# Rework of the last expert item and the output tail: column-half down projection, new placement table, split sums and stores

A Trainium2 kernel in raw Bass, reviewed for correctness before it was run.

## The reference

~~~python
import jax, jax.numpy as jnp
from jax import lax
import numpy as np
D_MODEL = 1024
BATCH = 1
SEQ = 512
DEPTH = 1
HEAD_DIM = 64
SWA_Q_HEADS = 8
SWA_KV_HEADS = 2
SWA_WINDOW = 128
FOX_HEADS = 8
BLOCK = 128
ROPE_THETA = 10000.0
N_EXPERTS = 32
TOP_K = 4
D_FF_EXPERT = D_MODEL
SWIGLU_LIMIT = 7.0
SWIGLU_ALPHA = 1.702
EPS = 1e-6
NEG = -1e30
ATTN_SCALE = HEAD_DIM ** -0.5
SWA_Q_W = SWA_Q_HEADS * HEAD_DIM
SWA_KV_W = SWA_KV_HEADS * HEAD_DIM
FOX_W = FOX_HEADS * HEAD_DIM
IN_SPLITS = (SWA_Q_W, SWA_KV_W, SWA_KV_W, FOX_W, FOX_W, FOX_W, FOX_HEADS, 2 * D_MODEL)
IN_W = SWA_Q_W + 2 * SWA_KV_W + 3 * FOX_W + FOX_HEADS + 2 * D_MODEL
kernel_name = "hybrid_swa_sink_fox_moe_block"
def rms_norm(x, g):
    xf = x.astype(jnp.float32)
    y = xf * lax.rsqrt(jnp.mean(xf * xf, axis=-1, keepdims=True) + EPS)
    return (y * g.astype(jnp.float32)).astype(x.dtype)
def rope(x, positions):
    half = HEAD_DIM // 2
    inv = ROPE_THETA ** (-jnp.arange(half, dtype=jnp.float32) / half)
    ang = positions.astype(jnp.float32)[..., None] * inv
    cos = jnp.cos(ang)[:, :, None, :]
    sin = jnp.sin(ang)[:, :, None, :]
    xf = x.astype(jnp.float32)
    x1, x2 = xf[..., :half], xf[..., half:]
    return jnp.concatenate([x1 * cos - x2 * sin, x2 * cos + x1 * sin], axis=-1).astype(x.dtype)
def split_cols(p):
    idx, acc = [], 0
    for w in IN_SPLITS[:-1]:
        acc += w
        idx.append(acc)
    return jnp.split(p, idx, axis=-1)
def swa_sink_attention(q, k, v, sinks):
    B, S = q.shape[0], q.shape[1]
    nb = S // BLOCK
    G = SWA_Q_HEADS // SWA_KV_HEADS
    qb = q.reshape(B, nb, BLOCK, SWA_KV_HEADS, G, HEAD_DIM)
    kb = k.reshape(B, nb, BLOCK, SWA_KV_HEADS, HEAD_DIM)
    vb = v.reshape(B, nb, BLOCK, SWA_KV_HEADS, HEAD_DIM)
    def with_prev(t):
        prev = jnp.pad(t[:, :-1], ((0, 0), (1, 0), (0, 0), (0, 0), (0, 0)))
        return jnp.concatenate([prev, t], axis=2)
    kk, vv = with_prev(kb), with_prev(vb)
    s = jnp.einsum('bnqhgd,bnkhd->bnhgqk', qb, kk).astype(jnp.float32) * ATTN_SCALE
    qi = jnp.arange(BLOCK)[:, None]
    kj = jnp.arange(2 * BLOCK)[None, :]
    delta = qi + BLOCK - kj
    blk = jnp.arange(nb)[:, None, None]
    valid = (delta >= 0) & (delta < SWA_WINDOW) & (blk * BLOCK + kj - BLOCK >= 0)
    s = jnp.where(valid[None, :, None, None], s, NEG)
    sink = sinks.astype(jnp.float32).reshape(1, 1, SWA_KV_HEADS, G, 1, 1)
    m = jnp.maximum(jnp.max(s, axis=-1, keepdims=True), sink)
    p = jnp.exp(s - m)
    p = p / (jnp.sum(p, axis=-1, keepdims=True) + jnp.exp(sink - m))
    o = jnp.einsum('bnhgqk,bnkhd->bnqhgd', p.astype(v.dtype), vv)
    return o.reshape(B, S, SWA_Q_W)
def forgetting_attention(q, k, v, log_f):
    B, S = q.shape[0], q.shape[1]
    nb = S // BLOCK
    c = jnp.cumsum(log_f, axis=1).transpose(0, 2, 1)
    qb = q.reshape(B, nb, BLOCK, FOX_HEADS, HEAD_DIM).transpose(1, 0, 2, 3, 4)
    cq = c.reshape(B, FOX_HEADS, nb, BLOCK).transpose(2, 0, 1, 3)
    k_pos = jnp.arange(S)
    def block(args):
        q_blk, c_blk, n = args
        s = jnp.einsum('bqhd,bkhd->bhqk', q_blk, k).astype(jnp.float32) * ATTN_SCALE
        s = s + c_blk[..., None] - c[:, :, None, :]
        q_pos = n * BLOCK + jnp.arange(BLOCK)
        s = jnp.where((k_pos[None, :] <= q_pos[:, None])[None, None], s, NEG)
        p = jax.nn.softmax(s, axis=-1).astype(v.dtype)
        return jnp.einsum('bhqk,bkhd->bqhd', p, v)
    o = lax.map(block, (qb, cq, jnp.arange(nb)))
    return o.transpose(1, 0, 2, 3, 4).reshape(B, S, FOX_W)
def moe_ffn(h, w_router, b_router, w_gate_up, b_gate_up, w_down, b_down):
    B, S, D = h.shape
    N = B * S
    t = h.reshape(N, D)
    logits = (t @ w_router).astype(jnp.float32) + b_router.astype(jnp.float32)
    top_val, top_idx = lax.top_k(logits, TOP_K)
    gate = jax.nn.softmax(top_val, axis=-1)
    e_flat = top_idx.reshape(-1).astype(jnp.int32)
    tok_flat = jnp.repeat(jnp.arange(N, dtype=jnp.int32), TOP_K)
    w_flat = gate.reshape(-1)
    order = jnp.argsort(e_flat)
    e_sorted = e_flat[order]
    counts = jnp.zeros((N_EXPERTS,), jnp.int32).at[e_flat].add(1)
    padded = (counts + BLOCK - 1) // BLOCK * BLOCK
    pad_end = jnp.cumsum(padded)
    pad_start = pad_end - padded
    grp_start = jnp.cumsum(counts) - counts
    rank = jnp.arange(N * TOP_K, dtype=jnp.int32) - grp_start[e_sorted]
    dest = pad_start[e_sorted] + rank
    cap = N * TOP_K + N_EXPERTS * BLOCK
    n_blk = cap // BLOCK
    row_tok = jnp.full((cap,), N, jnp.int32).at[dest].set(tok_flat[order])
    row_w = jnp.zeros((cap,), jnp.float32).at[dest].set(w_flat[order])
    blk_expert = jnp.minimum(jnp.searchsorted(pad_end, jnp.arange(n_blk, dtype=jnp.int32) * BLOCK, side='right'),
                             N_EXPERTS - 1).astype(jnp.int32)
    t_pad = jnp.concatenate([t, jnp.zeros((1, D), t.dtype)], axis=0)
    xin = t_pad[row_tok].reshape(n_blk, BLOCK, D)
    def expert_block(args):
        xb, e = args
        gu = xb @ w_gate_up[e] + b_gate_up[e]
        g, u = gu[:, :D_FF_EXPERT], gu[:, D_FF_EXPERT:]
        g = jnp.minimum(g, SWIGLU_LIMIT)
        u = jnp.clip(u, -SWIGLU_LIMIT, SWIGLU_LIMIT)
        a = (u + 1.0) * (g * jax.nn.sigmoid(SWIGLU_ALPHA * g))
        return a @ w_down[e] + b_down[e]
    yb = lax.map(expert_block, (xin, blk_expert)).reshape(cap, D)
    y = jax.ops.segment_sum(yb * row_w[:, None].astype(yb.dtype), row_tok, num_segments=N + 1)[:N]
    return y.reshape(B, S, D)
def hybrid_layer(x, positions, norm1_g, w_in, b_forget, b_gate, q_norm_swa, k_norm_swa, sinks,
                 q_norm_fox, k_norm_fox, w_o_swa, w_o_fox, w_out, norm2_g, w_router, b_router,
                 w_gate_up, b_gate_up, w_down, b_down):
    B, S, D = x.shape
    h = rms_norm(x, norm1_g)
    proj = h @ w_in
    qa, ka, va, qf, kf, vf, fl, gl = split_cols(proj)
    qa = rope(rms_norm(qa.reshape(B, S, SWA_Q_HEADS, HEAD_DIM), q_norm_swa), positions)
    ka = rope(rms_norm(ka.reshape(B, S, SWA_KV_HEADS, HEAD_DIM), k_norm_swa), positions)
    va = va.reshape(B, S, SWA_KV_HEADS, HEAD_DIM)
    out_a = swa_sink_attention(qa, ka, va, sinks)
    qf = rms_norm(qf.reshape(B, S, FOX_HEADS, HEAD_DIM), q_norm_fox)
    kf = rms_norm(kf.reshape(B, S, FOX_HEADS, HEAD_DIM), k_norm_fox)
    vf = vf.reshape(B, S, FOX_HEADS, HEAD_DIM)
    log_f = jax.nn.log_sigmoid((fl + b_forget).astype(jnp.float32))
    out_b = forgetting_attention(qf, kf, vf, log_f)
    gates = jax.nn.sigmoid(gl + b_gate)
    g_a, g_b = gates[..., :D_MODEL], gates[..., D_MODEL:]
    merged = g_a * (out_a @ w_o_swa) + g_b * (out_b @ w_o_fox)
    x = x + merged @ w_out
    h2 = rms_norm(x, norm2_g)
    return x + moe_ffn(h2, w_router, b_router, w_gate_up, b_gate_up, w_down, b_down)
def setup_inputs(seed: int = 0) -> dict:
    key = jax.random.key(seed)
    ks = jax.random.split(key, 24)
    f32 = jnp.float32
    def nrm(k, shape, scale):
        return jax.random.normal(k, shape, f32) * scale
    L = DEPTH
    return {
        "x": nrm(ks[0], (BATCH, SEQ, D_MODEL), 1.0),
        "positions": (jnp.arange(SEQ, dtype=jnp.int32)[None, :]
                      + jax.random.randint(ks[1], (BATCH, 1), 0, 4096, dtype=jnp.int32)),
        "norm1_g": 1.0 + nrm(ks[2], (L, D_MODEL), 0.02),
        "w_in": nrm(ks[3], (L, D_MODEL, IN_W), D_MODEL ** -0.5),
        "b_forget": 3.0 + nrm(ks[4], (L, FOX_HEADS), 0.5),
        "b_gate": nrm(ks[5], (L, 2 * D_MODEL), 0.02),
        "q_norm_swa": 1.0 + nrm(ks[6], (L, HEAD_DIM), 0.02),
        "k_norm_swa": 1.0 + nrm(ks[7], (L, HEAD_DIM), 0.02),
        "sinks": nrm(ks[8], (L, SWA_Q_HEADS), 0.5),
        "q_norm_fox": 1.0 + nrm(ks[9], (L, HEAD_DIM), 0.02),
        "k_norm_fox": 1.0 + nrm(ks[10], (L, HEAD_DIM), 0.02),
        "w_o_swa": nrm(ks[11], (L, SWA_Q_W, D_MODEL), SWA_Q_W ** -0.5),
        "w_o_fox": nrm(ks[12], (L, FOX_W, D_MODEL), FOX_W ** -0.5),
        "w_out": nrm(ks[13], (L, D_MODEL, D_MODEL), D_MODEL ** -0.5),
        "norm2_g": 1.0 + nrm(ks[14], (L, D_MODEL), 0.02),
        "w_router": nrm(ks[15], (L, D_MODEL, N_EXPERTS), D_MODEL ** -0.5),
        "b_router": nrm(ks[16], (L, N_EXPERTS), 0.01),
        "w_gate_up": nrm(ks[17], (L, N_EXPERTS, D_MODEL, 2 * D_FF_EXPERT), D_MODEL ** -0.5),
        "b_gate_up": nrm(ks[18], (L, N_EXPERTS, 2 * D_FF_EXPERT), 0.01),
        "w_down": nrm(ks[19], (L, N_EXPERTS, D_FF_EXPERT, D_MODEL), D_FF_EXPERT ** -0.5),
        "b_down": nrm(ks[20], (L, N_EXPERTS, D_MODEL), 0.01),
    }
def reference(x, positions, norm1_g, w_in, b_forget, b_gate, q_norm_swa, k_norm_swa, sinks,
              q_norm_fox, k_norm_fox, w_o_swa, w_o_fox, w_out, norm2_g, w_router, b_router,
              w_gate_up, b_gate_up, w_down, b_down):
    for l in range(DEPTH):
        x = hybrid_layer(x, positions, norm1_g[l], w_in[l], b_forget[l], b_gate[l],
                         q_norm_swa[l], k_norm_swa[l], sinks[l], q_norm_fox[l], k_norm_fox[l],
                         w_o_swa[l], w_o_fox[l], w_out[l], norm2_g[l], w_router[l], b_router[l],
                         w_gate_up[l], b_gate_up[l], w_down[l], b_down[l])
    return x
_drawn_inputs = setup_inputs
def setup_inputs(seed=0):
    import zlib
    import numpy as np
    out = dict(_drawn_inputs(seed))
    spreads = {}
    factors = {'b_gate': 4.408,
     'q_norm_swa': 3.457,
     'k_norm_swa': 3.969,
     'sinks': 31.057,
     'k_norm_fox': 3.563,
     'b_gate_up': 8.0,
     'b_down': 8.0}
    for name, (base, spread) in spreads.items():
        noise = np.random.default_rng([zlib.crc32(name.encode()), seed]).standard_normal(out[name].shape)
        drawn = base * np.exp(spread * noise) if base else spread * noise
        out[name] = __import__('jax').numpy.asarray(drawn.astype(out[name].dtype))
    for name, factor in factors.items():
        out[name] = (out[name] * factor).astype(out[name].dtype)
    return out
~~~

## The kernel before

This version passed the check below.

Parts that the change does not touch are left out, as marked.

~~~python
from contextlib import ExitStack
import numpy as np
import concourse.bass as bass
from concourse import mybir
F32 = mybir.dt.float32
F32R = mybir.dt.float32r
BF16 = mybir.dt.bfloat16
I32 = mybir.dt.int32
ALU = mybir.AluOpType
ACT = mybir.ActivationFunctionType
AX = mybir.AxisListType
P = 128
HD = 64
ROPE_THETA = 10000.0
TOP_K = 4
LIMIT = 7.0
ALPHA = 1.702
EPS = 1e-6
NEG = -1e30
SCALE = HD ** -0.5
GW = 256
GROUP = 32
N_GROUPS = 3
SLOTS = GROUP * N_GROUPS
MAGIC = 12582912.0
TWO_PI = 2.0 * np.pi
# ... lines 27 to 34 left out
def hybrid_block(nc, x, positions, norm1_g, w_in, b_forget, b_gate, q_norm_swa, k_norm_swa, sinks,
                 q_norm_fox, k_norm_fox, w_o_swa, w_o_fox, w_out, norm2_g, w_router, b_router,
                 w_gate_up, b_gate_up, w_down, b_down, out):
    T, D = x.shape[1:]
    NB, KD = T // P, D // P
    HF = b_forget.shape[1]
    HQ = sinks.shape[1]
    QW, FW = HQ * HD, HF * HD
    KV = (w_in.shape[2] - QW - 3 * FW - HF - 2 * D) // (2 * HD)
    KVW = KV * HD
    QKV = QW + 2 * KVW + 3 * FW
    E, F = w_gate_up.shape[1], w_down.shape[2]
    F2 = 2 * F
    assert (NB, KD, HQ, HF, KV, E, F, QKV) == (4, 8, 8, 8, 2, 32, 1024, 2304)
    KA, VA, QF = QW, QW + KVW, QW + 2 * KVW
    KF, VF = QF + FW, QF + 2 * FW
    FL, GATE = QKV, QKV + HF
    SWA_H, FOX_H = HQ + KV, 2 * HF
    N_QKV, N_GATE, N_O, N_OUT = QKV // GW, 2 * D // GW, D // GW, D // GW
    N_WIDE = N_QKV // 2
    QKV_OUT = N_WIDE + N_QKV % 2
    KH = KD // 2
    G_GATE, G_O = N_QKV, N_QKV + N_GATE
    G_OUT = G_O + N_O
    G_END = G_OUT + N_OUT
    SMALL, N_SMALL = 2 * GROUP, E // 2
    MAX_EXTRA = T * TOP_K // SMALL - 1
    LEVELS = -(-T // SMALL) - 1
    ITEMS = 2 * E + 2
    PAIRS = E // 2 - 1
    MAX_PAIRS = PAIRS + -(-MAX_EXTRA // 2)
# ... lines 66 to 70 left out
    with ExitStack() as ctx:
        base = (nc.sbuf_base + 63) // 64 * 64
        class Region:
# ... lines 74 to 82 left out
            def put(self, name, shape, dt=F32):
# ... lines 84 to 88 left out
                return t
        def in_place_of(old, name, shape, dt=F32):
            return nc.alloc_sbuf_tensor_at(name, shape, dt, offset=Region.offset[old])
        K = 1024
# ... lines 93 to 162 left out
        HN = SWA_H + FOX_H
# ... lines 164 to 262 left out
        at_place = r2.put("at_place", [E, E])
        big_col = r2.put("big_col", [E, 1])
        big_row = r2.put("big_row", [P, E])
        past = r2.put("past", [1, E // 2])
        pairs_f = r2.put("pairs_f", [1, 1])
        sel_f = r2.put("sel_f", [P, NB, SLOTS])
        assert r2.at <= y_end
        r2.rewind(28 * K)
        assert r2.end == work.start
        dn_odd1 = nc.alloc_sbuf_tensor_at("dn_odd1", [P, 4 * D], F32, offset=r2.at)
        r1.rewind()
        dn_odd0 = r1.put("dn_odd0", [P, 4 * D])
        act_gu = r1.put("act_gu", [P, 2 * KD, SLOTS])
        act_g, act_u = act_gu[:, 0:KD, :], act_gu[:, KD:, :]
        act_s = r1.put("act_s", [P, KD, SLOTS])
        gate_all = r1.put("gate_all", [P, ITEMS, 2])
        xT_odd = r1.put("xT_odd", [P, KD, 2 * GROUP])
        ps = ctx.enter_context(nc.psum_tensor("ps", [P, 8, 512], F32))
        SUM_STEPS = (1, 3, 5, 6)
        SUM_BANKS = slice(6, 8)
        LAST_BANKS = (slice(0, 2), slice(2, 4), slice(6, 8), slice(4, 6))
        BIAS_BANKS = (4, 5, 6, 7)
        xT_a = ps[:, 6, 0:5 * SLOTS].rearrange("p (k s) -> p k s", k=5)
        xT_b = ps[:, 7, 0:3 * SLOTS].rearrange("p (k s) -> p k s", k=3)
        list_v = ps[:, 3, 0:10].rearrange("p (a n) -> p a n", a=2)
        cnt_col, order_row, big_ps = ps[0:E, 4, 64:65], ps[0:1, 0, 0:E], ps[:, 0, E:2 * E]
        extra_ps = ps[:, 3, 128:128 + 3 * E].rearrange("p (a x) -> p a x", a=3)
        h2_dram = nc.dram_tensor("h2_dram", (T, D), F32, kind="Internal").ap()
        x_v = x[0].rearrange("(c p) d -> p c d", p=P)
        w_in_v = w_in[0].rearrange("(k p) n -> p k n", p=P)
        w_oa_v = w_o_swa[0].rearrange("(k p) n -> p k n", p=P)
        w_ob_v = w_o_fox[0].rearrange("(k p) n -> p k n", p=P)
        w_out_v = w_out[0].rearrange("(k p) n -> p k n", p=P)
        w_gu_v = w_gate_up.rearrange("l e (q p a) n -> (l e) q p (a n)", p=P, a=2)
        w_dn_v = w_down.rearrange("l e (j p k) n -> (l e) j p (k n)", p=P, k=4)
        def sem(name):
            return ctx.enter_context(nc.semaphore(name))
# ... lines 300 to 333 left out
                                                        sem("gateT_ready"))
        bdn_ps, bdn_out = sem("bdn_ps"), sem("bdn_out")
        items_ready, slots_ready = sem("items_ready"), sem("slots_ready")
        ranked, order_ps, order_ready = sem("ranked"), sem("order_ps"), sem("order_ready")
        cnt_ps, gates0_ps, rows0_ready = sem("cnt_ps"), sem("gates0_ps"), sem("rows0_ready")
        extra_ready, extra_ps_done, tables = sem("extra_ready"), sem("extra_ps_done"), sem("tables")
        row_sum, gates_step = sem("row_sum"), sem("gates_step")
        sel_ready, list_ps, idx_ready, xg_in = sem("sel_ready"), sem("list_ps"), sem("idx_ready"), sem("xg_in")
        xT_ps, xT_ready = sem("xT_ps"), sem("xT_ready")
        gu_used = [sem(f"gu_used{q}") for q in range(KD // 2)]
        bank_done, gu_out, gu_biased = sem("bank_done"), sem("gu_out"), sem("gu_biased")
        g_ready, u_ready, sig_ready, gs_ready = sem("g_ready"), sem("u_ready"), sem("sig_ready"), sem("gs_ready")
        a_ready = sem("a_ready")
        dn_used = [sem(f"dn_used{j}") for j in (0, 1)]
        y_high, y_kept, put_ready = sem("y_high"), sem("y_kept"), sem("put_ready")
        sums_ps, sums_added, out_done = sem("sums_ps"), sem("sums_added"), sem("out_done")
        row_copied, turn = sem("row_copied"), sem("turn")
        sel_wide = sem("sel_wide")
        x_raw, token_ready = sem("x_raw"), sem("token_ready")
        def groups(i):
            return N_GROUPS - i % 2
        def groups_before(i):
            return 3 * i - i // 2
        def lists_before(i):
            return 2 * i - i // 2
        def counted(per_pair, at, pair):
            return at if pair is None else pair * per_pair + at
        def gu_chunk(k):
            return gu_head[:, k, :] if k < 6 else gu_tail[:, k - 6, :]
        def dn_chunk(i, j):
            return (dn_odd0, dn_odd1)[j][:, :] if i % 2 else dn_even[:, j, :]
        def gu_columns(k, j):
# ... lines 366 to 373 left out
        NU = len(units)
        NP = NU // 2
        QKT = [(s, j) for s in range(4) for j in range((HQ // 2, KV, HF // 2, HF // 2)[s])]
        QKT_BANK = (4, 5, 2, 3)
# ... lines 378 to 385 left out
        BLOCKS = NU // 8
# ... lines 387 to 409 left out
        def _(sp):
            for c in range(NB):
                sp.dma_start(x_tok[:, c, :], x_v[:, c, :]).then_inc(x_in[c], 16)
            for g in range(G_END):
                if g >= 2:
# ... lines 415 to 450 left out
            def load_dn(e, i, j):
                src = w_dn_v[e, j] if isinstance(e, int) else w_dn_v[bass.ds(e, 1), j].rearrange("a p n -> (a p) n")
                sp.dma_start(dn_chunk(i, j), src).then_inc(dn_in[i % 2][j], 16)
            sp.wait_ge(m_sum, KD)
            for q in range(3):
# ... lines 456 to 475 left out
                    sp.wait_ge(bank_done, counted(5, groups_before(i), pair))
            for q in range(KD // 2):
                gu_free(q, 1)
                load_gu(e1, q)
            sp.wait_ge(items_ready, 1)
            n_pairs = sp.value_load(pairs[0:1, 0:1], min_val=PAIRS, max_val=MAX_PAIRS)
            with sp.Fori(0, n_pairs) as pair:
                for i in (2, 3):
                    e = sp.value_load(experts[0:1, bass.ds(pair * 2 + i, 1)], min_val=0, max_val=E - 1)
                    for q in range(KD // 2):
                        gu_free(q, i, pair)
                        load_gu(e, q)
                    for j in (0, 1):
                        sp.wait_ge(dn_used[j], counted(2, i - 1, pair))
                        load_dn(e, i, j)
            for c in range(NB):
                sp.wait_ge(sums_added, n_pairs * 4 + (c + 6))
                sp.dma_start(out[0, c * P:(c + 1) * P, :], x_tok[:, c, :]).then_inc(out_done, 16)
            sp.wait_ge(out_done, 16 * NB)
        @block.gpsimd
        def _(pool):
            steps = [0]
            def then(ins):
                steps[0] += 1
                ins.then_inc(pool_step, 1)
                pool.wait_ge(pool_step, steps[0])
            g = nc.gpsimd
            then(g.memset(ident[:, :], 0.0))
            then(g.affine_select(out=ident[:, :], in_=ident[:, :], compare_op=ALU.not_equal, fill=1.0,
                                 base=0, pattern=[[-1, P]], channel_multiplier=1))
            g.tensor_copy(ident_b[:, :], ident[:, :]).then_inc(ident_done, 1)
            g.memset(minus_half[:, :, :], -0.5)
            g.memset(wfl[:, :, HF:], 0.0)
            g.memset(lf[:, :, :], 0.0)
# ... lines 510 to 545 left out
            ins.then_inc(tables, 1)
            pool.wait_ge(var_ready, 1)
            g.tensor_tensor(rstd[:, 0, :], ssq[:, 0, :], minus_half[:, 0, 0:NB], ALU.pow).then_inc(rstd_ready, 1)
            for c in range(NB):
                pool.wait_ge(hs_var, c + 1)
                g.tensor_tensor(hs_r[:, c, :], hs_sum[:, c, :], minus_half[:, c, :], ALU.pow).then_inc(hs_rstd, 1)
            for u in range(BLOCKS):
                pool.wait_ge(rden_done, u + 1)
                if u >= 2:
                    pool.wait_ge(rden_ps, steps_before(u - 1))
                g.tensor_copy(rden_wide[:, u % 2], bc(rden[:, 8 * u:8 * u + 8], 2, HD)).then_inc(den_ready, 1)
            pool.wait_ge(group_done, G_END)
            g.iota(slot_i[:, 0, :], pattern=[[0, 2], [1, 2 * GROUP]], base=0, channel_multiplier=0)
            then(g.iota(slot_i[:, 1, :], pattern=[[0, 4], [1, GROUP]], base=2 * GROUP, channel_multiplier=0))
            g.tensor_copy(slot_of[:, :, :], slot_i[:, :, :]).then_inc(slots_ready, 1)
            pool.wait_ge(var_ready, 2)
            g.tensor_tensor(rstd[:, 1, :], ssq[:, 1, :], minus_half[:, 0, 0:NB], ALU.pow).then_inc(rstd_ready, 1)
            pool.wait_ge(logits_ps, 1)
            then(g.iota(token_i[:, :], pattern=[[1, T]], base=0, channel_multiplier=0))
            then(g.tensor_copy(token_of[:, :], token_i[:, :]))
            def gather(i):
                n = 2 * GROUP if i % 2 else SLOTS
                g.indirect_dma_start(out=xg[0:n, :], out_offset=None, in_=h2_dram[:, :],
                                     in_offset=bass.IndirectOffsetOnAxis(ap=idx_g[0:n, 0:1], axis=0)).then_inc(xg_in, 16)
            def put(table, n):
                g.tensor_scalar(table[:, :], token_of[:, :], put_row[:, n:n + 1], None, ALU.is_equal).then_inc(put_ready, 1)
            pool.wait_ge(h2_stored, 16 * NB)
            pool.wait_ge(idx_ready, 2)
            gather(1)
            pool.wait_ge(idx_ready, 3)
            pool.wait_ge(x_raw, 2)
            gather(2)
            pool.wait_ge(items_ready, 1)
            n_pairs = pool.value_load(pairs[0:1, 0:1], min_val=PAIRS, max_val=MAX_PAIRS)
            pool.wait_ge(bdn_ps, 8)
            g.memset(y_hi[2][:, :].bitcast(F32), 0.0)
            then(g.memset(y_lo[2][:, :].bitcast(F32), 0.0))
            g.tensor_copy(put_odd[:, :], y_lo[2][:, :].bitcast(F32)).then_inc(put_ready, 1)
            then(g.tensor_copy(put_row[:, 1:3], row_all[:, 0, :]))
            put(put_even, 1)
            put(put_even_b, 2)
            with pool.Fori(0, n_pairs) as pair:
                pool.wait_ge(idx_ready, pair * 2 + 4)
                pool.wait_ge(x_raw, pair * 2 + 3)
                pool.sem_inc(turn, 1)
                gather(1)
                pool.wait_ge(sums_ps, pair * 4 + 4)
                g.tensor_copy(put_row[:, 0:1], row_all[:, bass.ds(pair * 2 + 1, 1), 0:1].rearrange("p a n -> p (a n)"))
                g.tensor_copy(put_row[:, 1:3], row_all[:, bass.ds(pair * 2 + 2, 1), :].rearrange("p a n -> p (a n)")).then_inc(row_copied, 1)
                pool.wait_ge(row_copied, pair + 1)
                pool.sem_inc(turn, 1)
                put(put_odd, 0)
                put(put_even, 1)
                put(put_even_b, 2)
                pool.wait_ge(idx_ready, pair * 2 + 5)
                pool.wait_ge(x_raw, pair * 2 + 4)
                pool.sem_inc(turn, 1)
                gather(2)
            pool.wait_ge(sums_ps, n_pairs * 4 + 4)
            g.tensor_copy(put_row[:, 0:1], row_all[:, bass.ds(n_pairs * 2 + 1, 1), 0:1].rearrange("p a n -> p (a n)")).then_inc(row_copied, 1)
            pool.wait_ge(row_copied, n_pairs + 1)
            pool.sem_inc(turn, 1)
            put(put_odd, 0)
        @block.scalar
        def _(act):
            sc = nc.scalar
            act.dma_start(vec_rows[0:8, :], norm1_g[0].rearrange("(r c) -> r c", c=P)).then_inc(rows_in, 16)
            act.dma_start(vec_rows[8:16, :], norm2_g[0].rearrange("(r c) -> r c", c=P)).then_inc(rows_in, 16)
            act.dma_start(vec_rows[16:32, :], b_gate[0].rearrange("(r c) -> r c", c=P)).then_inc(rows_in, 16)
            act.dma_start(bgu_rows[:, :], b_gate_up[0]).then_inc(rows_in, 16)
            for c in range(NB):
                act.wait_ge(x_in[c], 16)
                sc.activation(hn_tok[:, c, :], x_tok[:, c, :], ACT.Square,
                              accum_out=ssq[:, 0, c:c + 1]).then_inc(squared, 1)
            def split_high(g):
                act.wait_ge(stage_in[g % 2], stage_waits[g])
                if g >= 2:
                    act.wait_ge(group_done, g - 1)
# ... lines 624 to 629 left out
            for k in range(KD):
                act.wait_ge(hT_ps, k + 1)
                sc.activation(hT_h[:, k, :], ps[:, k % 4, :], ACT.Identity,
                              scale=vcol[:, k:k + 1]).then_inc(hT_hi, 1)
            split_high(1)
            for g in range(G_GATE):
# ... lines 636 to 645 left out
            for g in range(G_GATE, G_O):
# ... lines 647 to 660 left out
                if c == 0:
                    act.wait_ge(ang_ready, 1)
                    sc.activation(sin_t[:, :, :], ang[:, :, :], ACT.Sin)
                    sc.activation(cos_t[:, :, :], ang[:, :, :], ACT.Sin, scale=0.5).then_inc(sin_ready, 1)
                if c == 4:
                    act.wait_ge(fl_abs, 1)
                    sc.activation(fl_a[:, :, :], fl_a[:, :, :], ACT.Exp, scale=-1.0).then_inc(fl_exp, 1)
                    act.wait_ge(fl_exp, 1)
                    sc.activation(fl_a[:, :, :], fl_a[:, :, :], ACT.Ln, bias=1.0).then_inc(fl_ln, 1)
# ... lines 670 to 676 left out
            for n in range(1, len(QKT), 2):
                s, j = QKT[n]
                act.wait_ge(qkT_ps, n + 1)
                dst, src, scale = turned(s, j)
                sc.activation(dst, src, ACT.Identity, scale=scale).then_inc(qkT_out[1], 1)
            def keep_even_turned(m):
                act.wait_ge(pT_ps, m + 1)
# ... lines 684 to 686 left out
            def keep_rden(u, s):
                own, cols, bank = scale_columns(u, s)
                act.wait_ge(rden_ps, steps_before(u) + s + 1)
                act.wait_ge(o_scaled, steps_before(u))
                sc.copy(r_sb[:, own], ps[:, bank, cols]).then_inc(rden_out, 1)
            def keep_high(u):
                ks, cols = heads_of(u)
                act.wait_ge(o_scaled, steps_before(u + 1))
                sc.copy(oT_h[:, ks, cols], o_f[:, u % 2, :].rearrange("p (k n) -> p k n", k=4)).then_inc(oT_hi, 1)
            for n in range(NU):
                if n >= 2 and n % 2 == 0:
# ... lines 698 to 702 left out
                sc.activation(p_sb[:, n % 4, 0:w], ps[:, n % 4, 0:w], ACT.Exp, bias=nb[:, n:n + 1],
                              scale=SCALE, accum_out=den[:, n:n + 1]).then_inc(probs, 1)
                if n % 16 == 15:
                    act.wait_ge(snk_in, n // 16 + 1)
# ... lines 707 to 722 left out
            def keep_odd(k):
                act.wait_ge(h2T_ps, k + 1)
                sc.activation(h2T[:, k, :], ps[:, 5, :], ACT.Identity,
                              scale=vcol[:, 8 + k:9 + k]).then_inc(h2T_out[1], 1)
            for m in range(N_OUT):
                if m + 1 < N_OUT:
# ... lines 729 to 738 left out
            for c in range(NB):
                sc.activation(h2n[:, c, :], x_tok[:, c, :], ACT.Identity, scale=rstd[:, 1, c:c + 1]).then_inc(h2_ready, 1)
                if c == 1:
                    act.wait_ge(r_shifted, 1)
                    sc.activation(r_ex[:, :, :], r_ex[:, :, :], ACT.Exp).then_inc(r_exp, 1)
            act.wait_ge(sel_ready, 1)
            sc.copy(sel_f[:, :, 0:2 * GROUP], sel[:, :, 0, 0:2 * GROUP])
            sc.copy(sel_f[:, :, 2 * GROUP:], sel[:, :, 1, 0:GROUP]).then_inc(sel_wide, 1)
            act.wait_ge(gateT_ps, 1)
            sc.copy(gateT[:, :], ps[:, 5, 0:P]).then_inc(gateT_ready, 1)
            def sigmoid(i, pair=None):
                s = slice(0, groups(i) * GROUP)
                act.wait_ge(g_ready, counted(2, i + 1, pair))
                if i > 0:
                    act.wait_ge(gs_ready, counted(2, i, pair))
                sc.activation(act_s[:, :, s], act_g[:, :, s], ACT.Sigmoid, scale=ALPHA).then_inc(sig_ready, 1)
            def weigh(i, pair=None):
                col = slice(i, i + 1) if pair is None else bass.ds(pair * 2 + i, 1)
                act.wait_ge(dn_used[1], counted(2, i + 1, pair))
                for a in (0,) if i % 2 else (0, 1):
                    ins = sc.activation(y_hi[i % 2 * 2 + a][:, :], ps[:, 5 - a, :], ACT.Identity,
                                        scale=gate_all[:, col, a:a + 1].rearrange("p a n -> p (a n)"))
                ins.then_inc(y_high, 1)
            sigmoid(0)
            act.wait_ge(items_ready, 1)
            n_pairs = act.value_load(pairs[0:1, 0:1], min_val=PAIRS, max_val=MAX_PAIRS)
            act.wait_ge(put_ready, 1)
            with act.Fori(0, n_pairs) as pair:
                for i in (1, 2):
                    sigmoid(i, pair)
                    weigh(i - 1, pair)
            weigh(0, n_pairs)
            sigmoid(1, n_pairs)
            weigh(1, n_pairs)
        @block.vector
        def _(dve):
            v = nc.vector
            steps = [0]
            def then(ins):
                steps[0] += 1
                ins.then_inc(dve_step, 1)
                dve.wait_ge(dve_step, steps[0])
            def split_low(g):
                dve.wait_ge(split_hi, g + 1)
                v.tensor_tensor(st_l[:, g % 2], st_w[:, g % 2], st_h[:, g % 2].bitcast(F32),
                                ALU.subtract).then_inc(split_lo, 1)
            dve.wait_ge(squared, NB)
            v.tensor_scalar(ssq[:, 0, :], ssq[:, 0, :], 1.0 / D, EPS, ALU.mult, ALU.add).then_inc(var_ready, 1)
            dve.wait_ge(rows_ps, 1)
            v.tensor_copy(vcol[:, :], ps[:, 6, 0:32]).then_inc(vcol_ready, 1)
            dve.wait_ge(rstd_ready, 1)
            for c in range(NB):
                v.tensor_scalar(hn_tok[:, c, :], x_tok[:, c, :], rstd[:, 0, c:c + 1], None, ALU.mult).then_inc(hn_ready, 1)
            split_low(0)
            dve.wait_ge(vcol_ready, 1)
            for k in range(KD):
                dve.wait_ge(hT_hi, k + 1)
                v.scalar_tensor_tensor(out=hT_l[:, k, :], in0=ps[:, k % 4, :], scalar=vcol[:, k:k + 1],
                                       in1=hT_h[:, k, :].bitcast(F32), op0=ALU.mult,
                                       op1=ALU.subtract).then_inc(hT_ready, 1)
            split_low(1)
            dve.wait_ge(wfl_hi, 1)
            v.tensor_tensor(wfl_hl[:, :, 32:64], wfl[:, :, :], wfl_hl[:, :, 0:32].bitcast(F32),
                            ALU.subtract).then_inc(wfl_ready, 1)
            dve.wait_ge(rows_ps, 2)
            v.tensor_copy(bgu[:, :, :].rearrange("p e j -> p j e"),
# ... lines 805 to 896 left out
            for n in range(0, len(QKT), 2):
                s, j = QKT[n]
                dve.wait_ge(qkT_ps, n + 1)
                dst, src, scale = turned(s, j)
                v.tensor_scalar(dst, src, scale, None, ALU.mult).then_inc(qkT_out[0], 1)
            def finish_sums(u):
                c, b, _ = units[8 * u]
                dve.wait_ge(probs, 8 * u + 8)
                sums = den[:, 8 * u:8 * u + 8]
                if b == 0:
                    dve.wait_ge(snk_exp, u // 2 + 1)
                    then(v.tensor_tensor(sums, sums, snk[:, :], ALU.add))
                v.reciprocal(rden[:, 8 * u:8 * u + 8], sums).then_inc(rden_done, 1)
            def scale_heads(u, s):
                own, fox = scale_columns(u, s)[0], units[8 * u][1]
# ... lines 912 to 916 left out
            def keep_rest(u):
                ks, cols = heads_of(u)
                dve.wait_ge(oT_hi, u + 1)
                v.tensor_tensor(oT_l[:, ks, cols], o_f[:, u % 2, :].rearrange("p (k n) -> p k n", k=4),
                                oT_h[:, ks, cols].bitcast(F32), ALU.subtract).then_inc(oT_ready, 1)
            for p in range(NP + 1):
                if p < NP:
# ... lines 924 to 952 left out
            def merge_low(j):
                dve.wait_ge(m_hi, j + 1)
                v.tensor_tensor(mT_l[:, j, :], merge_s[:, j % 2, :], mT_h[:, j, :].bitcast(F32),
                                ALU.subtract).then_inc(m_ready, 1)
            for g in range(G_O, G_OUT):
                if g > G_O:
# ... lines 959 to 1068 left out
            def turn_rows(i, pair=None):
# ... lines 1070 to 1081 left out
                dve.wait_ge(x_raw, counted(2, i + 1, pair))
                v.tensor_tensor(turned_rows, turned_rows, bc(g2_near[:, :], 2, groups(i) * GROUP), ALU.mult).then_inc(xT_ready, 1)
            def turn_out(i, pair=None):
                if i > 0:
                    dve.wait_ge(a_ready, counted(2, i, pair))
                for n in range(groups(i)):
                    dve.wait_ge(bank_done, counted(5, groups_before(i) + n + 1, pair))
                    ins = v.transpose(act_gu[:, :, n * GROUP:(n + 1) * GROUP].rearrange("p (b k) s -> p b k s", k=4),
                                      ps[:, n, :].rearrange("p (b r k) -> p b k r", b=4, k=4))
                ins.then_inc(gu_out, 1)
            def activate(i, e, pair=None):
                at = bgu[:, e, :] if isinstance(e, int) else bgu[:, bass.ds(e, 1), :].rearrange("p a j -> p (a j)")
                rows = slice(0, groups(i) * GROUP)
                dve.wait_ge(gu_out, counted(2, i + 1, pair))
                v.tensor_tensor(act_gu[:, :, rows], act_gu[:, :, rows], bc(at, 2, groups(i) * GROUP), ALU.add).then_inc(gu_biased, 1)
                dve.wait_ge(gu_biased, counted(2, i + 1, pair))
                v.tensor_scalar(act_g[:, :, rows], act_g[:, :, rows], LIMIT, None, ALU.min).then_inc(g_ready, 1)
                v.tensor_scalar(act_u[:, :, rows], act_u[:, :, rows], LIMIT, -LIMIT, ALU.min, ALU.max).then_inc(u_ready, 1)
                dve.wait_ge(sig_ready, counted(2, i + 1, pair))
                v.tensor_tensor(act_g[:, :, rows], act_g[:, :, rows], act_s[:, :, rows], ALU.mult).then_inc(gs_ready, 1)
                dve.wait_ge(gs_ready, counted(2, i + 1, pair))
                dve.wait_ge(u_ready, counted(2, i + 1, pair))
                if i > 0:
                    dve.wait_ge(dn_used[1], counted(2, i, pair))
                v.scalar_tensor_tensor(out=aT[:, :, rows], in0=act_u[:, :, rows], scalar=1.0, in1=act_g[:, :, rows],
                                       op0=ALU.add, op1=ALU.mult).then_inc(a_ready, 1)
            def keep_low(i, pair=None):
                col = slice(i, i + 1) if pair is None else bass.ds(pair * 2 + i, 1)
                dve.wait_ge(y_high, counted(2, i + 1, pair))
                for a in (0,) if i % 2 else (0, 1):
                    n = i % 2 * 2 + a
                    ins = v.scalar_tensor_tensor(out=y_lo[n][:, :], in0=ps[:, 5 - a, :],
                                                 scalar=gate_all[:, col, a:a + 1].rearrange("p a n -> p (a n)"),
                                                 in1=y_hi[n][:, :].bitcast(F32), op0=ALU.mult, op1=ALU.subtract)
                ins.then_inc(y_kept, 1)
            def add_sums(c, n, banks=SUM_BANKS):
                dve.wait_ge(sums_ps, n)
                v.tensor_tensor(x_tok[:, c, :].rearrange("p (h n) -> p h n", h=2), x_tok[:, c, :].rearrange("p (h n) -> p h n", h=2),
                                ps[:, banks, :], ALU.add).then_inc(sums_added, 1)
            def add_bias(h):
                for c in range(NB):
# ... lines 1123 to 1143 left out
            then(v.tensor_copy(row_tab[:, :, :, 3], r_ex[:, :, :]))
            v.tensor_tensor(row_tab[:, :, :, 4], r_ex[:, :, :], row_tab[:, :, :, 3], ALU.subtract).then_inc(rows0_ready, 1)
            dve.wait_ge(order_ps, 1)
            v.tensor_copy(experts[:, 0:E], order_row).then_inc(order_ready, 1)
# ... lines 1148 to 1203 left out
            with dve.Fori(0, n_pairs) as pair:
                for i in (1, 2):
                    e = dve.value_load(experts[0:1, bass.ds(pair * 2 + i, 1)], min_val=0, max_val=E - 1)
                    later = dve.value_load(experts[0:1, bass.ds(pair * 2 + (i + 2), 1)], min_val=0, max_val=E - 1)
                    pick(i + 2, later, pair)
                    if i == 2:
                        for c in range(NB):
                            add_sums(c, pair * 4 + (c + 1))
                    turn_out(i, pair)
                    turn_rows(i + 1, pair)
                    index(i + 2, pair)
                    keep_gates(i + 2, pair)
                    activate(i, e, pair)
                    keep_low(i - 1, pair)
            keep_low(0, n_pairs)
            add_sums(0, n_pairs * 4 + 1)
            add_sums(1, n_pairs * 4 + 2, LAST_BANKS[1])
            e = dve.value_load(experts[0:1, bass.ds(n_pairs * 2 + 1, 1)], min_val=0, max_val=E - 1)
            turn_out(1, n_pairs)
            activate(1, e, n_pairs)
            add_sums(2, n_pairs * 4 + 3)
            add_sums(3, n_pairs * 4 + 4, LAST_BANKS[1])
            keep_low(1, n_pairs)
            for c in range(NB):
                dve.wait_ge(sums_added, n_pairs * 4 + (c + 2))
                add_sums(c, n_pairs * 4 + (c + 5), LAST_BANKS[c])
        @block.tensor
        def _(pe):
            pe.wait_ge(ident_done, 1)
            pe.wait_ge(rows_in, 64)
            pe.transpose(ps[:, 6, 0:32], vec_rows[:, :], ident[0:32, 0:32]).then_inc(rows_ps, 1)
            for j in range(2 * KD):
                ins = pe.transpose(ps[:, 7, j * E:(j + 1) * E], bgu_rows[:, every_fourth(j)], ident[0:E, 0:E])
            ins.then_inc(rows_ps, 1)
            for k in range(KD):
                if k >= 4:
                    pe.wait_ge(hT_ready, k - 3)
                for c in range(NB):
                    if k == 0:
                        pe.wait_ge(hn_ready, c + 1)
                    ins = pe.transpose(ps[:, k % 4, c * P:(c + 1) * P], hn_tok[:, c, k * P:(k + 1) * P], ident[:, :])
# ... lines 1245 to 1261 left out
            def token_group(bank, buffer, xh, xl, waits=False):
                for c in range(NB):
                    dst = ps[:, bank + c // 2, c % 2 * GW:(c % 2 + 1) * GW]
                    s = slice(c * P, (c + 1) * P)
                    ins = rows_times_group(dst, xh[:, :, s], xl[:, :, s], st_h[:, buffer], st_l[:, buffer],
                                           waits and c == 0)
                ins.then_inc(group_done, 1)
            def wide_half(w, half):
# ... lines 1270 to 1508 left out
            def first_rows(ks):
# ... lines 1510 to 1515 left out
                return ins
            def sums(parts, c, n, banks=SUM_BANKS):
                pe.wait_ge(sums_added, n)
                for at, (table, y) in enumerate(parts):
                    for half in (y_hi[y], y_lo[y]):
# ... lines 1521 to 1525 left out
                return ins
            def pair_sums(c, pair, banks=SUM_BANKS, added=None):
                if c == 0:
                    pe.wait_ge(y_kept, pair * 2 + 2)
                    pe.wait_ge(put_ready, pair * 3 + 3)
                ins = sums(((put_odd, 2), (put_even, 0), (put_even_b, 1)), c, pair * 4 + ((c if added is None else added) + 1), banks)
                ins.then_inc(sums_ps, 1)
            def bias_rows(h):
                pe.wait_ge(gateT_ready, 1)
# ... lines 1535 to 1541 left out
            def gate_up(i, pair=None, last=False):
                pe.wait_ge(xT_ready, counted(2, i + 1, pair))
                if i > 0:
                    pe.wait_ge(gu_out, counted(2, i, pair))
                for k in range(KD):
                    if k % 2 == 0:
                        pe.wait_ge(gu_in[k // 2], counted(32, i * 16 + 16, pair))
                    for n in range(groups(i)):
                        for j in range(4):
                            ins = pe.matmul(ps[j * GROUP:(j + 1) * GROUP, n, :], rows_of(i)[:, k, n * GROUP:(n + 1) * GROUP],
                                            gu_columns(k, j), start=(k == 0), stop=(k == KD - 1))
                        if k == KD - 1:
                            ins.then_inc(bank_done, 1)
                    if k % 2 and k < KD - 1:
                        ins.then_inc(gu_used[k // 2], 1)
                    if i == 2 and k in SUM_STEPS:
                        pair_sums(SUM_STEPS.index(k), pair)
                    if last and k == 3:
                        down(0, pair)
                    if last and k == 5:
                        pair_sums(0, pair)
                    if last and k == 6:
                        pair_sums(1, pair, LAST_BANKS[1], added=0)
                    if i == 0 and k == 1:
                        lists(1)
                    if i == 0 and k in (2, 5):
                        bias_rows(k // 4)
                    if i == 0 and k == 3:
                        extras()
            def extras():
                pe.wait_ge(extra_ready, 1)
                pe.wait_ge(gates_step, 3)
                for a, col in enumerate((x_expert, x_first, x_low)):
                    ins = pe.matmul(extra_ps[:, a, :], col[:, :].broadcast_to([E, P]), eyes[0:E, :], start=True, stop=True)
                ins.then_inc(extra_ps_done, 1)
            def down(i, pair=None):
                pe.wait_ge(a_ready, counted(2, i + 1, pair))
                pe.wait_ge(y_kept, counted(2, i + 1, pair))
                if i == 0:
                    pe.wait_ge(sums_added, counted(4, 1, pair))
                for j in (0, 1):
                    pe.wait_ge(dn_in[i % 2][j], counted(16, i // 2 * 16 + 16, pair))
                    for k in range(4):
                        for u in range(4):
# ... lines 1586 to 1612 left out
            for a in (0, 1):
                for c in range(NB):
                    ins = pe.matmul(list_v[:, a, 2:5], sel[:, c, a, :], row_tab[:, c, 0, 2:5], start=(c == 0), stop=(c == NB - 1))
            ins.then_inc(gates0_ps, 1)
            keep_warm(6)
            gate_up(0)
            lists(2)
            pe.wait_ge(items_ready, 1)
            n_pairs = pe.value_load(pairs[0:1, 0:1], min_val=PAIRS, max_val=MAX_PAIRS)
            with pe.Fori(0, n_pairs) as pair:
                for i in (1, 2):
                    gate_up(i, pair)
                    lists(i + 2, pair)
                    down(i - 1, pair)
            gate_up(1, n_pairs, last=True)
            pair_sums(2, n_pairs, added=1)
            pair_sums(3, n_pairs, LAST_BANKS[1], added=2)
            down(1, n_pairs)
            pe.wait_ge(y_kept, n_pairs * 2 + 3)
            pe.wait_ge(put_ready, n_pairs * 3 + 4)
            for c in range(NB):
                sums(((put_odd, 2),), c, n_pairs * 4 + 5, LAST_BANKS[c]).then_inc(sums_ps, 1)
_INS = ["x", "positions", "norm1_g", "w_in", "b_forget", "b_gate", "q_norm_swa", "k_norm_swa", "sinks",
        "q_norm_fox", "k_norm_fox", "w_o_swa", "w_o_fox", "w_out", "norm2_g", "w_router", "b_router",
        "w_gate_up", "b_gate_up", "w_down", "b_down"]
def kernel(**inputs):
    import numpy as _np
    import concourse.bacc as _bacc
    from concourse.bass_utils import run_bass_kernel_spmd as _run
    nc = _bacc.Bacc("TRN2", target_bir_lowering=False, num_devices=1)
    arrays, args = {}, []
    for name in _INS:
        a = _np.ascontiguousarray(inputs[name])
        arrays[f"in_{name}_dram"] = a
        args.append(nc.dram_tensor(f"in_{name}_dram", a.shape, mybir.dt.from_np(a.dtype), kind="ExternalInput").ap())
    args.append(nc.dram_tensor("out_0_dram", inputs["x"].shape, F32, kind="ExternalOutput").ap())
    hybrid_block(nc, *args)
# ... lines 1650 to 1652 left out
~~~

## The change

The change shortens the tail after the last expert item. The final down projection is computed one 512-column half at a time, with the contraction split over two pairs of 32-partition tiles. Half 0 is then weighed, scattered to tokens, added and stored while half 1 is still in the matrix engine. A separate placement table and separate hi/lo tiles, laid over activation buffers that are free by then, let Pool and PE prepare the last item before the previous pair's sums finish.

~~~diff
--- before.py
+++ after.py
@@ -274,14 +274,19 @@
         dn_odd0 = r1.put("dn_odd0", [P, 4 * D])
         act_gu = r1.put("act_gu", [P, 2 * KD, SLOTS])
         act_g, act_u = act_gu[:, 0:KD, :], act_gu[:, KD:, :]
         act_s = r1.put("act_s", [P, KD, SLOTS])
+        put_last = in_place_of("act_s", "put_last", [P, T], F32R)
+        y_last_hi = in_place_of("act_gu", "y_last_hi", [P, D // 2], F32R)
+        y_last_lo = nc.alloc_sbuf_tensor_at("y_last_lo", [P, D // 2], F32R, offset=Region.offset["act_gu"] + 2 * K)
+        y_last = ((y_last_hi, y_last_lo), (y_hi[2], y_lo[2]))
         gate_all = r1.put("gate_all", [P, ITEMS, 2])
         xT_odd = r1.put("xT_odd", [P, KD, 2 * GROUP])
         ps = ctx.enter_context(nc.psum_tensor("ps", [P, 8, 512], F32))
         SUM_STEPS = (1, 3, 5, 6)
         SUM_BANKS = slice(6, 8)
         LAST_BANKS = (slice(0, 2), slice(2, 4), slice(6, 8), slice(4, 6))
+        LAST_COLUMN_BANKS = ((0, 1, 2, 3), (6, 7, 5, 0))
         BIAS_BANKS = (4, 5, 6, 7)
         xT_a = ps[:, 6, 0:5 * SLOTS].rearrange("p (k s) -> p k s", k=5)
         xT_b = ps[:, 7, 0:3 * SLOTS].rearrange("p (k s) -> p k s", k=3)
         list_v = ps[:, 3, 0:10].rearrange("p (a n) -> p a n", a=2)
@@ -345,8 +350,9 @@
         g_ready, u_ready, sig_ready, gs_ready = sem("g_ready"), sem("u_ready"), sem("sig_ready"), sem("gs_ready")
         a_ready = sem("a_ready")
         dn_used = [sem(f"dn_used{j}") for j in (0, 1)]
         y_high, y_kept, put_ready = sem("y_high"), sem("y_kept"), sem("put_ready")
+        last_down_done, last_high, last_kept = sem("last_down_done"), sem("last_high"), sem("last_kept")
         sums_ps, sums_added, out_done = sem("sums_ps"), sem("sums_added"), sem("out_done")
         row_copied, turn = sem("row_copied"), sem("turn")
         sel_wide = sem("sel_wide")
         x_raw, token_ready = sem("x_raw"), sem("token_ready")
@@ -487,12 +493,14 @@
                         load_gu(e, q)
                     for j in (0, 1):
                         sp.wait_ge(dn_used[j], counted(2, i - 1, pair))
                         load_dn(e, i, j)
-            for c in range(NB):
-                sp.wait_ge(sums_added, n_pairs * 4 + (c + 6))
-                sp.dma_start(out[0, c * P:(c + 1) * P, :], x_tok[:, c, :]).then_inc(out_done, 16)
-            sp.wait_ge(out_done, 16 * NB)
+            for h in (0, 1):
+                for c in range(NB):
+                    sp.wait_ge(sums_added, n_pairs * 4 + (h * NB + c + 6))
+                    cols = slice(h * 512, (h + 1) * 512)
+                    sp.dma_start(out[0, c * P:(c + 1) * P, cols], x_tok[:, c, cols]).then_inc(out_done, 16)
+            sp.wait_ge(out_done, 2 * 16 * NB)
         @block.gpsimd
         def _(pool):
             steps = [0]
             def then(ins):
@@ -600,13 +608,13 @@
                 pool.wait_ge(idx_ready, pair * 2 + 5)
                 pool.wait_ge(x_raw, pair * 2 + 4)
                 pool.sem_inc(turn, 1)
                 gather(2)
-            pool.wait_ge(sums_ps, n_pairs * 4 + 4)
+            pool.wait_ge(a_ready, n_pairs * 2 + 2)
             g.tensor_copy(put_row[:, 0:1], row_all[:, bass.ds(n_pairs * 2 + 1, 1), 0:1].rearrange("p a n -> p (a n)")).then_inc(row_copied, 1)
             pool.wait_ge(row_copied, n_pairs + 1)
             pool.sem_inc(turn, 1)
-            put(put_odd, 0)
+            put(put_last, 0)
         @block.scalar
         def _(act):
             sc = nc.scalar
             act.dma_start(vec_rows[0:8, :], norm1_g[0].rearrange("(r c) -> r c", c=P)).then_inc(rows_in, 16)
@@ -768,9 +776,12 @@
                     sigmoid(i, pair)
                     weigh(i - 1, pair)
             weigh(0, n_pairs)
             sigmoid(1, n_pairs)
-            weigh(1, n_pairs)
+            for h in (0, 1):
+                act.wait_ge(last_down_done, h + 1)
+                sc.activation(y_last[h][0][:, :], ps[:, 5 - h, :], ACT.Identity,
+                              scale=gate_all[:, bass.ds(n_pairs * 2 + 1, 1), 0:1].rearrange("p a n -> p (a n)")).then_inc(last_high, 1)
         @block.vector
         def _(dve):
             v = nc.vector
             steps = [0]
@@ -1215,19 +1226,31 @@
                     keep_gates(i + 2, pair)
                     activate(i, e, pair)
                     keep_low(i - 1, pair)
             keep_low(0, n_pairs)
-            add_sums(0, n_pairs * 4 + 1)
-            add_sums(1, n_pairs * 4 + 2, LAST_BANKS[1])
             e = dve.value_load(experts[0:1, bass.ds(n_pairs * 2 + 1, 1)], min_val=0, max_val=E - 1)
             turn_out(1, n_pairs)
             activate(1, e, n_pairs)
-            add_sums(2, n_pairs * 4 + 3)
-            add_sums(3, n_pairs * 4 + 4, LAST_BANKS[1])
-            keep_low(1, n_pairs)
-            for c in range(NB):
+            add_sums(0, n_pairs * 4 + 1)
+            add_sums(1, n_pairs * 4 + 2, LAST_BANKS[1])
+            add_sums(2, n_pairs * 4 + 3, LAST_BANKS[0])
+            def keep_last_low(h):
+                dve.wait_ge(last_high, h + 1)
+                v.scalar_tensor_tensor(out=y_last[h][1][:, :], in0=ps[:, 5 - h, :],
+                                       scalar=gate_all[:, bass.ds(n_pairs * 2 + 1, 1), 0:1].rearrange("p a n -> p (a n)"),
+                                       in1=y_last[h][0][:, :].bitcast(F32), op0=ALU.mult, op1=ALU.subtract).then_inc(last_kept, 1)
+            def add_last(c, h):
+                cols = slice(h * 512, (h + 1) * 512)
                 dve.wait_ge(sums_added, n_pairs * 4 + (c + 2))
-                add_sums(c, n_pairs * 4 + (c + 5), LAST_BANKS[c])
+                dve.wait_ge(sums_ps, n_pairs * 4 + (h * NB + c + 5))
+                v.tensor_tensor(x_tok[:, c, cols], x_tok[:, c, cols], ps[:, LAST_COLUMN_BANKS[h][c], :], ALU.add).then_inc(sums_added, 1)
+            keep_last_low(0)
+            add_sums(3, n_pairs * 4 + 4)
+            for c in range(NB):
+                add_last(c, 0)
+            keep_last_low(1)
+            for c in range(NB):
+                add_last(c, 1)
         @block.tensor
         def _(pe):
             pe.wait_ge(ident_done, 1)
             pe.wait_ge(rows_in, 64)
@@ -1557,12 +1580,8 @@
                     if i == 2 and k in SUM_STEPS:
                         pair_sums(SUM_STEPS.index(k), pair)
                     if last and k == 3:
                         down(0, pair)
-                    if last and k == 5:
-                        pair_sums(0, pair)
-                    if last and k == 6:
-                        pair_sums(1, pair, LAST_BANKS[1], added=0)
                     if i == 0 and k == 1:
                         lists(1)
                     if i == 0 and k in (2, 5):
                         bias_rows(k // 4)
@@ -1624,15 +1643,42 @@
                     gate_up(i, pair)
                     lists(i + 2, pair)
                     down(i - 1, pair)
             gate_up(1, n_pairs, last=True)
-            pair_sums(2, n_pairs, added=1)
-            pair_sums(3, n_pairs, LAST_BANKS[1], added=2)
-            down(1, n_pairs)
-            pe.wait_ge(y_kept, n_pairs * 2 + 3)
-            pe.wait_ge(put_ready, n_pairs * 3 + 4)
-            for c in range(NB):
-                sums(((put_odd, 2),), c, n_pairs * 4 + 5, LAST_BANKS[c]).then_inc(sums_ps, 1)
+            pair_sums(0, n_pairs)
+            pair_sums(1, n_pairs, LAST_BANKS[1], added=0)
+            pe.wait_ge(gu_out, n_pairs * 2 + 2)
+            pair_sums(2, n_pairs, LAST_BANKS[0], added=0)
+            def last_down(h, steps):
+                for k2 in steps:
+                    if h == 0 and k2 % 2 == 0:
+                        pe.wait_ge(dn_in[1][k2 // 2], n_pairs * 16 + 16)
+                    for u in range(4):
+                        k = 2 * k2 + u // 2
+                        col = k % 4 * D + h * 512
+                        ins = pe.matmul(ps[u * GROUP:(u + 1) * GROUP, 5 - h, :], aT[:, k, u % 2 * GROUP:(u % 2 + 1) * GROUP],
+                                        dn_chunk(1, k // 4)[:, col:col + 512], start=(k2 == 0), stop=(k2 == 3))
+                return ins
+            def last_sums(h):
+                pe.wait_ge(last_kept, h + 1)
+                for c in range(NB):
+                    if h == 0 and c == 0:
+                        pe.wait_ge(put_ready, n_pairs * 3 + 4)
+                        pe.wait_ge(sums_added, n_pairs * 4 + 4)
+                    elif h == 1:
+                        pe.wait_ge(sums_added, n_pairs * 4 + (6 if c == NB - 1 else 5))
+                    for at, y in enumerate(y_last[h]):
+                        ins = pe.matmul(ps[:, LAST_COLUMN_BANKS[h][c], :], put_last[:, c * P:(c + 1) * P], y[:, :],
+                                        start=(at == 0), stop=(at == 1))
+                    ins.then_inc(sums_ps, 1)
+            pe.wait_ge(a_ready, n_pairs * 2 + 2)
+            pe.wait_ge(y_kept, n_pairs * 2 + 2)
+            last_down(0, range(4)).then_inc(last_down_done, 1)
+            pair_sums(3, n_pairs, added=1)
+            last_down(1, (0, 1))
+            last_sums(0)
+            last_down(1, (2, 3)).then_inc(last_down_done, 1)
+            last_sums(1)
 _INS = ["x", "positions", "norm1_g", "w_in", "b_forget", "b_gate", "q_norm_swa", "k_norm_swa", "sinks",
         "q_norm_fox", "k_norm_fox", "w_o_swa", "w_o_fox", "w_out", "norm2_g", "w_router", "b_router",
         "w_gate_up", "b_gate_up", "w_down", "b_down"]
 def kernel(**inputs):
~~~

## The check

The check is the build for the chip, then a run in the instruction-level simulator with its race detector on. The run must end, and the outputs must be finite and agree with the reference within bounds. The ways it can end:

A. it passes
B. a data race: two accesses to the same memory (SBUF, PSUM or DRAM) that nothing orders, a PSUM bank conflict among them
C. a semaphore race: a wait that different increments can meet, or an increment or clear that is not ordered with a wait and can change what the wait sees
D. deadlock or hang: instructions wait on each other for ever, whether the build finds the cycle, the simulator stops, or the run times out
E. NaN or inf turns up in an output or on the way
F. wrong values: finite, but they differ from the reference by more than the check allows
G. a read of memory that was never written or still holds another tile's data, or an access out of bounds
H. the build refuses the kernel: no space, an operand or instruction that the hardware rules do not allow, or a check of the builder such as low-precision accumulation
I. the chip stops the program with an error

## The review, before the run

Let n = `n_pairs`.

**Layout.** `last_down` uses `k = 2 * k2 + u // 2`, so partitions 0–63 and 64–127 hold even-k and odd-k partial sums of the same 64 slots. The list-0 slot iota repeats 0..63 twice, so `gate_all[:, item, 0]` and `put_row[:, 0]` carry both copies. The full 128-row product with `put_last` therefore adds the two partials. `k // 4` and `k % 4 * D` match `(j p k)` in `w_dn_v`. Every quadrant has its own start and stop, and banks 5 and 4 are fully written.

**Overlays.** `put_last` takes 2048 bytes of `act_s` (3072). The two `y_last` tiles take 4096 bytes of `act_gu` (6144). Pool waits `a_ready >= 2n+2`, the last activation. DVE waited on `gs_ready` before issuing that instruction, so all uses of `act_s` are over. ACT writes `y_last_hi` only after `last_down_done`, which PE reaches after waiting on `a_ready`. `y_hi[2]` and `y_lo[2]` are rewritten after `last_down_done >= 2`, behind `pair_sums(3)` in PE order.

**sums_added.** It is 4n+1 on leaving the loop. The four `add_sums` bring it to 4n+5, half 0 to 4n+9 and half 1 to 4n+13. SP waits 4n+6..9 and then 4n+10..13, which match. `out_done` reaches 128.

**sums_ps.** The pair sums reach 4n+4 and the last sums reach 4n+12. `add_last` waits `4n + 4h + c + 5`, which matches.

**Other counts.** `put_ready` ends at 3n+4. `dn_in[1]` needs 16n+16, as before. Nothing still waits on the increments of `dn_used`, `y_high` or `y_kept` that were dropped.

**Banks.**
- 0,1: `pair_sums(2)` follows `gu_out >= 2n+2`.
- 2,3: the DVE reads of the lists precede `y_kept = 2n+2`.
- 6,7: `pair_sums(3)` waits 4n+2, so `add_sums(0)` is done.
- 0–3 for half 0: wait 4n+4 covers `add_sums(1)` and `add_sums(2)`.
- 6,7 for half 1: wait 4n+5 covers `add_sums(3)`.
- 5 for half 1: `last_kept >= 1` covers both the ACT and DVE reads.
- 0 again: wait 4n+6 covers `add_last(0, 0)`.
- 4: its open accumulation group shares no bank with `last_sums(0)`.

**Deadlock.** DVE's final turn-out and activation need only `gate_up`, `down(0)` and ACT. The order is then `add_sums` 0–2, low half 0, `add_sums(3)`, half 0, low half 1, half 1. PE produces each input before its next wait on DVE. No cycle was found.

**Stores.** Half 0 reads `x_tok[:, c, 0:512]` while DVE writes only columns 512–1023 of that chunk.

**Dtypes.** All operands of the last sums are F32R and are written as F32R. The operands of `last_down` are `aT` and the down-weight chunks that the old `down` used.

**Least trusted place.** Pool's last `g.tensor_copy(put_row[:, 0:1], ...)` overwrites the scalar that `put(put_odd, 0)` read in the last trip. Before, `sums_ps >= 4n+4` implied `put_ready >= 3n+3`. Now `a_ready >= 2n+2` does not. `pair_sums(0)` has moved out of `gate_up`, so the final activation no longer depends on that table. Only Pool's program order separates the read from the write.

It is a write after a read in the same partition on the same engine, with two further table builds and a gather between them. Each Q7 core runs its share in order, so the value cannot be lost. A detector that demands a semaphore even here would report it. The guard on `a_ready` in `turn_out` shows the author waiting for such a case elsewhere. However, the wait on `gs_ready` in `sigmoid` is redundant, so that guard may be caution only.

Chances: A 0.60, B 0.27, C 0.02, D 0.03, E 0.01, F 0.03, G 0.01, H 0.03, I 0.00.

Forecast: A

## The result

The version failed with a data race.

~~~text
RaceCondition: Single-core race (core 0)
WRITE(put_row_174) without proper synchronization with prior op READ(put_row_174) which is Pool instruction #238, but this WRITE is only synchronized with Pool instructions through #237.
Prior Instruction I-765 :  PL TensorScalarPtr out=[dt.float32r@put_odd_165_set:[[512, 128], [1, 512]]] in=[dt.float32@token_of_166_set:[[512, 128], [1, 512]], dt.float32@put_row_174_set:[[3, 128], [1, 1]]] op0=AluOpType.is_equal reverse0=False op1=AluOpType.bypass reverse1=False apply_transpose=False is_tensor_scalar_addr=False is_scalar_tensor_tensor=False is_tensor_tensor_scan=False negate_second_output=False  update:S[put_ready]++1
Current Instruction I-783 :  PL TensorCopy out=[dt.float32@put_row_174_set:[[3, 128], [1, 1]]] in=[dt.float32@row_all_175_set:R[Pool_tmp_790][[132, 128], [1, 1]]]  update:S[row_copied]++1
~~~

## The repair

A later version passed the same check. Against the failing version:

~~~diff
--- before.py
+++ after.py
@@ -604,18 +604,19 @@
                 pool.sem_inc(turn, 1)
                 put(put_odd, 0)
                 put(put_even, 1)
                 put(put_even_b, 2)
                 pool.wait_ge(idx_ready, pair * 2 + 5)
                 pool.wait_ge(x_raw, pair * 2 + 4)
                 pool.sem_inc(turn, 1)
                 gather(2)
             pool.wait_ge(a_ready, n_pairs * 2 + 2)
+            pool.wait_ge(put_ready, n_pairs * 3 + 3)
             g.tensor_copy(put_row[:, 0:1], row_all[:, bass.ds(n_pairs * 2 + 1, 1), 0:1].rearrange("p a n -> p (a n)")).then_inc(row_copied, 1)
             pool.wait_ge(row_copied, n_pairs + 1)
             pool.sem_inc(turn, 1)
             put(put_last, 0)
         @block.scalar
         def _(act):
             sc = nc.scalar
             act.dma_start(vec_rows[0:8, :], norm1_g[0].rearrange("(r c) -> r c", c=P)).then_inc(rows_in, 16)
             act.dma_start(vec_rows[8:16, :], norm2_g[0].rearrange("(r c) -> r c", c=P)).then_inc(rows_in, 16)
~~~

## Why

**The fault.** Pool's tail now reads:

`pool.wait_ge(a_ready, n_pairs * 2 + 2)`
`g.tensor_copy(put_row[:, 0:1], ...).then_inc(row_copied, 1)`

That copy overwrites column 0 of `put_row`. In the last loop trip, `put(put_odd, 0)` read the same column as its per-partition scalar. No wait orders the completion of that read before the write.

**Matching the message to the code.** The prior instruction is an `is_equal` into `put_odd` with `update:S[put_ready]++1`. After the change, only `put(put_odd, 0)` inside the loop fits.

The current instruction copies one column of `row_all` into `put_row` and carries `update:S[row_copied]++1`. The loop's one-column copy carries no increment, because there the two-column copy has it. So the writer is the copy after the loop.

The detector places the write after "Pool instructions through #237", while the read is #238. This fits `pool.wait_ge(row_copied, pair + 1)`, the last wait on Pool's own work. It covers the two-column copy, the last copy before `put(put_odd, 0)`. That #237 is this copy, and not the `turn` increment between the two, is inferred, since the message does not print it.

**The count.** Let n = `n_pairs`. `put_ready` gets 3 increments before the loop and 3 per trip, so it ends the loop at 3n+3. The last trip's three puts give 3n+1, 3n+2 and 3n+3, and `put_odd` is the first of them.

Before the change Pool waited for `sums_ps >= 4n+4`. PE raises `sums_ps` above 4n only after `pair_sums(0, n_pairs)` has passed `pe.wait_ge(put_ready, pair * 3 + 3)`, which is 3n+3. So the wait on PE's sums also proved that Pool's read of `put_row` had finished. Inside the loop `pool.wait_ge(sums_ps, pair * 4 + 4)` does the same on every trip.

The change took that proof away in two steps:
- Pool waits for `a_ready >= 2n+2` instead. That covers the new table `put_last`, which lies over `act_s`.
- `pair_sums(0, n_pairs)` moved out of `gate_up(..., last=True)` to after it. DVE's first two `add_sums` moved behind `activate(1, e, n_pairs)`.

What leads to `a_ready = 2n+2` is then `gate_up`, `down(0)`, the turn-out and the sigmoid. The last `put_ready` wait on that path is in the last loop trip's `pair_sums`, for 3(n-1)+3 = 3n. It covers the puts of the trip before, not 3n+1. The rows for item 2n+1 come from `gather(1)`, which Pool issues before the puts of its last trip, so they give no order either.

The other two puts read columns 1 and 2, and the write touches column 0 only. So only #238 conflicts.

**The repair.** The whole diff is one line: `pool.wait_ge(put_ready, n_pairs * 3 + 3)` ahead of the copy. 3n+3 is every increment made up to there, so it can be met only once the `put_odd` read is complete. All of them come from earlier Pool instructions, and the wait adds no cycle. It restores an ordering by completion and does not merely hide the report. `put_last`, the column halves, the bank table and the split stores stay as they were, and that version passed, so they are not part of the fault.

**Not settled.** The run stopped at this race, and the failing version's output values were not shown. A wait for 3n+1 might have been enough; not run.

## On a chip

Probably only the checker objects: the GPSIMD engine page says each Q7 core serves its own 16 partitions of every instruction and starts the next one when its share of the last is done. Both accesses here cover the same 128 partitions, and two more table builds stand between them. No chip run is shown, and the page measures stale reads across cores, not this write after a read.

## The review in hindsight

The review found the exact pair of instructions, stated that `a_ready >= 2n+2` no longer implies `put_ready >= 3n+3`, and gave the right reason, the move of `pair_sums(0)`. It then chose A, with B at 0.27.

The step that went wrong is "Each Q7 core runs its share in order, so the value cannot be lost." That argues about the chip, while the check asks whether a completion wait orders the two accesses. The review named the other case, "A detector that demands a semaphore even here would report it", but its forecast of A rested on program order on Pool satisfying the detector.

The code pointed the other way. In `turn_out`, DVE waits for its own `a_ready` before it rewrites `act_gu`, a same-engine write after a read. The old Pool tail had an equivalent order through `sums_ps`. The review saw the first guard and set it aside because a different wait, `gs_ready` in `sigmoid`, was redundant. One spare wait does not show that another is spare.

## What to carry to other kernels

When a wait is replaced by an earlier one, list everything the old wait proved through the other engine's own waits, including that this engine's earlier reads had finished. A new buffer may remove one reason for the wait and leave another standing. Under this race detector, program order on Pool did not order this write after the read: the write needed a wait that implies the reader's completion, as the old wait on `sums_ps` did through PE and the repair's wait on `put_ready` does directly. Moving work on a second engine can cut such a chain as surely as editing the wait itself.
